# A change to a kernel

A Trainium2 kernel in Tile. Each change is traced through the code before it is run; then its result is given, and at the end why.

## The inputs

From the reference program:

~~~python
D_MODEL = 1024
BATCH = 1
SEQ = 1024
DEPTH = 1
N_MEM = 256
D_MIX = D_MODEL
ML_HEADS = 4
ML_DH = D_MIX // 2 // ML_HEADS
ML_W = ML_HEADS * ML_DH
ML_CHUNK = 64
CONV_W = 4
FX_HEADS = 8
FX_DH = (D_MIX - ML_W) // FX_HEADS
FX_W = FX_HEADS * FX_DH
Q_BLOCK = 128
X_HEADS = 4
X_DH = D_MODEL // X_HEADS
D_FF = 4 * D_MODEL
EPS = 1e-6
IN_SIZES = (2 * ML_W, ML_W, ML_W, ML_HEADS, ML_HEADS, FX_W, FX_W, FX_W, FX_HEADS)
IN_COLS = 4 * ML_W + 2 * ML_HEADS + 3 * FX_W + FX_HEADS
kernel_name = "hymba_mlstm_fox_hybrid"
_drawn_inputs = setup_inputs
def setup_inputs(seed: int = 0) -> dict:
    key = jax.random.key(seed)
    ks = jax.random.split(key, 24)
    f32 = jnp.float32
    def w(k, shape, fan_in):
        return jax.random.normal(k, shape, f32) * (fan_in ** -0.5)
    def gain(k, shape):
        return 1.0 + 0.1 * jax.random.normal(k, shape, f32)
    def small(k, shape):
        return 0.01 * jax.random.normal(k, shape, f32)
    return {
        "x": jax.random.normal(ks[0], (BATCH, SEQ, D_MODEL), f32),
        "mem": jax.random.normal(ks[1], (BATCH, N_MEM, D_MODEL), f32),
        "ln1": gain(ks[2], (DEPTH, D_MODEL)),
        "w_in": w(ks[3], (DEPTH, D_MODEL, IN_COLS), D_MODEL),
        "ml_conv_w": w(ks[4], (DEPTH, CONV_W, 2 * ML_W), CONV_W),
        "ml_conv_b": small(ks[5], (DEPTH, 2 * ML_W)),
        "ml_b_i": small(ks[6], (DEPTH, ML_HEADS)),
        "ml_b_f": 3.0 + 0.1 * jax.random.normal(ks[7], (DEPTH, ML_HEADS), f32),
        "ml_norm": gain(ks[8], (DEPTH, ML_W)),
        "fx_b_f": 3.0 + 0.1 * jax.random.normal(ks[9], (DEPTH, FX_HEADS), f32),
        "w_out": w(ks[10], (DEPTH, D_MIX, D_MODEL), D_MIX),
        "ln_x": gain(ks[11], (DEPTH, D_MODEL)),
        "ln_mem": gain(ks[12], (DEPTH, D_MODEL)),
        "w_xq": w(ks[13], (DEPTH, D_MODEL, D_MODEL), D_MODEL),
        "w_xkv": w(ks[14], (DEPTH, D_MODEL, 2 * D_MODEL), D_MODEL),
        "w_xo": w(ks[15], (DEPTH, D_MODEL, D_MODEL), D_MODEL),
        "ln2": gain(ks[16], (DEPTH, D_MODEL)),
        "w_ff1": w(ks[17], (DEPTH, D_MODEL, D_FF), D_MODEL),
        "w_ff2": w(ks[18], (DEPTH, D_FF, D_MODEL), D_FF),
        "ln_f": gain(ks[19], (D_MODEL,)),
    }
def setup_inputs(seed=0):
    import zlib
    import numpy as np
    out = dict(_drawn_inputs(seed))
    spreads = {}
    factors = {'ml_conv_b': 8.0,
     'ml_b_i': 64.0,
     'ml_b_f': 30.192,
     'fx_b_f': 31.696,
     'ln_x': 5.23,
     'ln_mem': 3.704}
    for name, (base, spread) in spreads.items():
        noise = np.random.default_rng([zlib.crc32(name.encode()), seed]).standard_normal(out[name].shape)
        drawn = base * np.exp(spread * noise) if base else spread * noise
        out[name] = __import__('jax').numpy.asarray(drawn.astype(out[name].dtype))
    for name, factor in factors.items():
        out[name] = (out[name] * factor).astype(out[name].dtype)
    return out
~~~

## The kernel

This version passes the check below. Parts that the changes do not touch are left out, as marked.

~~~python
from contextlib import ExitStack
import numpy as np
import concourse.bass as bass
import concourse.tile as tile
from concourse import mybir
from concourse._compat import with_exitstack
F32 = mybir.dt.float32
F32R = mybir.dt.float32r
AF = mybir.ActivationFunctionType
ALU = mybir.AluOpType
PSUM = bass.MemoryType.PSUM
DRAM = bass.MemoryType.DRAM
P = 128
T = 1024
TH = 512
D = 1024
KT = D // P
NM = 256
MLH = 4
FXH = 8
FXD = 64
XH = 4
DFF = 4096
KX = 1
CA, CB = {0: (2, 2), 1: (1, 2), 2: (1, 4)}[KX]
EPS = 1e-6
BIG = 1e30
def log1p_poly(degree=11):
    n = 400
    t = np.cos(np.pi * (np.arange(n) + 0.5) / n)
    x = (t + 1) / 2
    c = np.polynomial.chebyshev.Chebyshev.fit(x, np.log1p(x) / x, degree - 1, domain=[0, 1])
    return [float(v) for v in c.convert(kind=np.polynomial.Polynomial).coef[::-1]]
@with_exitstack
def hybrid_layer(ctx: ExitStack, tc: tile.TileContext, a: dict, out: bass.AP):
    nc = tc.nc
    v, s, g = nc.vector, nc.scalar, nc.gpsimd
    pool = ctx.enter_context(tc.tile_pool(name="sb", bufs=1))
    psum = ctx.enter_context(tc.tile_pool(name="ps", bufs=1, space=PSUM))
    dram = ctx.enter_context(tc.tile_pool(name="dr", bufs=1, space=DRAM))
    count = [0]
    def name(tag):
        count[0] += 1
        return f"{tag}_{count[0]}"
    def sb(tag, shape, bufs, dt=F32):
        return pool.tile(shape, dt, tag=tag, name=name(tag), bufs=bufs)
    def act(dt=F32R):
        return sb("act", [P, 8, TH], 7, dt)
    def quarters(dt=F32):
        t = act(dt).rearrange("p (i a) b -> p i (a b)", i=4)
        return [t[:, i] for i in range(4)]
    BUFS = dict(a=1, b=2, c=2, d=2, e=2, f=2, p=2, y=1)
    def w4(shape=(P, 1024), dt=F32):
        t = sb("w4", [P, 1024], 5, dt)[: shape[0]]
        return t.rearrange("p (a b) -> p a b", b=shape[2]) if len(shape) == 3 else t
    def z4():
        return sb("z4", [P, T + 3], 2)
    def w2(tag, n=512, dt=F32, p=P):
        return sb("r_" + tag, [P, 512], BUFS[tag], dt)[:p, :n]
    def col(tag, n=1, bufs=3):
        return sb("c_" + tag, [P, 8], bufs)[:, :n]
    PBUFS = dict(sc=3, mm=2, tp=2, ov=1)
    def ps_tile(tag):
        return psum.tile([P, 512], F32, tag=tag, name=name(tag), bufs=PBUFS[tag])
    def sc():
        return ps_tile("sc")
    def tp():
        return ps_tile("tp")
    def ov_():
        return ps_tile("ov")
    turn = [0]
    banks = ["mm", "tp"]
    def mm():
        tag = banks[turn[0] % len(banks)]
        turn[0] += 1
        return ps_tile(tag)
    def const(n, shape, dt=F32):
        return pool.tile(shape, dt, tag=n, name=n, bufs=1)
# ... lines 79 to 92 left out
    vec = const("vec", [P, a["vec"].shape[1]])
    def split(hi, lo, src, scale=None):
        if scale is None:
            s.activation(hi, src, AF.Copy)
            return v.tensor_tensor(out=lo, in0=src, in1=hi.bitcast(F32), op=ALU.subtract)
        else:
            s.activation(hi, src, AF.Copy, scale=scale)
            return v.scalar_tensor_tensor(out=lo, in0=src, scalar=scale, in1=hi.bitcast(F32), op0=ALU.mult, op1=ALU.subtract)
    aid = [v]
    spare = {}
    def rotate(*tags):
        spare[tags] = spare.get(tags, -1) + 1
        return w2(tags[spare[tags] % len(tags)])
    def weights(src, n=1024):
        return weight_parts(weight_load(src, n))
    def weight_load(src, n=1024):
        raw = sb("wr", [P, 1024], 2)[:, :n]
        load(raw, src)
        return raw
    def weight_parts(raw):
        n = raw.shape[1]
        hi = sb("wh", [P, 1024], 3, F32R)[:, :n]
        lo = sb("wl", [P, 1024], 3, F32R)[:, :n]
        parts = 2 if aid[0] is g else 1
        for i in range(parts):
            c = slice(i * n // parts, (i + 1) * n // parts)
            s.activation(hi[:, c], raw[:, c], AF.Copy)
        for i in range(parts):
            c = slice(i * n // parts, (i + 1) * n // parts)
            (v if i else aid[0]).tensor_tensor(out=lo[:, c], in0=raw[:, c], in1=hi[:, c].bitcast(F32), op=ALU.subtract)
        return hi, lo
    def mm3(ps, w, x, first, last, more=False):
        nc.tensor.matmul(ps, w[1], x[0], start=first, stop=False, skip_group_check=more)
        nc.tensor.matmul(ps, w[0], x[1], start=False, stop=False, skip_group_check=more)
        nc.tensor.matmul(ps, w[0], x[0], start=False, stop=last, skip_group_check=more)
    def both(pair, f):
        return f(pair[0]), f(pair[1])
    def rsqrt_cols(out_, sums, scale, n):
        var = col("var", n)
        v.tensor_scalar(out=var, in0=sums, scalar1=scale, scalar2=EPS, op0=ALU.mult, op1=ALU.add)
        y = col("y", n)
        g.tensor_tensor(out=y, in0=var, in1=half[:, :n], op=ALU.pow)
        t = col("t", n)
        v.tensor_tensor(out=t, in0=y, in1=y, op=ALU.mult)
        v.tensor_tensor(out=t, in0=t, in1=var, op=ALU.mult)
        v.tensor_scalar(out=t, in0=t, scalar1=-0.5, scalar2=1.5, op0=ALU.mult, op1=ALU.add)
        v.tensor_tensor(out=out_, in0=y, in1=t, op=ALU.mult)
    def spread(ps, cols, n):
        for t in range(n):
            nc.tensor.matmul(ps[:, t * P : (t + 1) * P], cols[:, t : t + 1].broadcast_to([P, P]), ident, start=True, stop=True)
    def sum_cols(ps, src, n):
        for t in range(n):
            nc.tensor.matmul(ps[:, t : t + 1], src[:, t * P : (t + 1) * P], ones, start=True, stop=True)
    def square_sum(acc, x, first, by=s, add=v):
        sq = acc if first else w2("c")[:, : x.shape[-1]]
        if by is s:
            s.activation(sq, x, AF.Square)
        else:
            by.tensor_tensor(out=sq, in0=x, in1=x, op=ALU.mult)
        if not first:
            add.tensor_tensor(out=acc, in0=sq, in1=acc, op=ALU.add)
    def rsqrt_row(acc, r, nt, parts=1, bank=None):
        bank = bank or ov_
        ps = bank()
        for t in range(nt):
            for e in range(parts):
                at = (e * nt + t) * P
                nc.tensor.matmul(ps[:, t : t + 1], acc[:, at : at + P], ones, start=e == 0, stop=e == parts - 1)
        rsqrt_cols(r, ps[:, :nt], 1.0 / D, nt)
        rb = bank()
        spread(rb, r, nt)
        return rb[:, : nt * P]
    row = const("row", [P, T])
    rcol = const("rcol", [P, 8])
    def proj(w, x, tiles, kn=KT, order=None, into=None):
        wv = both(w, lambda t: t.rearrange("p (k c) -> p k c", k=kn))
        for half, n in order or [(hf, n) for n in range(tiles) for hf in range(2)]:
            ps = mm() if into is None else into
            for k in range(kn):
                mm3(ps, both(wv, lambda t: t[:, k, n * P : (n + 1) * P]), both(x[half], lambda t: t[:, k]), k == 0, k == kn - 1)
            yield n, half, ps
    VEC = {}
    at = 0
    for n_, w_ in (("ln1", 8), ("ln_x", 8), ("ln_mem", 8), ("ln2", 8), ("ln_f", 8), ("conv_w", 32), ("conv_b", 8), ("ml_norm", 4), ("b_i", 1), ("b_f", 1)):
        VEC[n_] = at
        at += w_
    load(vec, a["vec"])
    kxd = dram.tile([XH, P, 2, 2, NM], F32, name="kxd")
    vxd = dram.tile([XH, P, 2, 2, NM], F32, name="vxd")
    hmd = dram.tile([P, 2, KT, NM], F32, name="hmd")
# ... lines 183 to 198 left out
    def mem_keys(hm, n):
        w = both(weights(a["w_xk"][n]), lambda t: t.rearrange("p (k c) -> p k c", k=KT))
        ps = mm()
        for k in range(KT):
            mm3(ps[:, :NM], both(w, lambda t: t[:, k]), (hm[:, 0, k], hm[:, 1, k]), k == 0, k == KT - 1)
        lo = w2("p", NM)
        with tc.high_priority():
            v.tensor_tensor(out=lo, in0=ps[:, :NM], in1=row_m, op=ALU.mult)
        hi = w2("p", NM, F32R)
        split(hi, lo.bitcast(F32R), lo)
        load(kxd[n // 2, :, 0, n % 2], hi.bitcast(F32))
        load(kxd[n // 2, :, 1, n % 2], lo)
    def mem_values(hm, hd):
        ws = [both(weights(a["w_xv"][hd, i]), lambda t: t.rearrange("p (k c) -> p k c", k=4)) for i in range(2)]
        for t in range(2):
            ps = mm()[:, :NM]
            for k in range(KT):
                x = (hm[:, 0, k, t * P : (t + 1) * P], hm[:, 1, k, t * P : (t + 1) * P])
                mm3(ps, x, both(ws[k // 4], lambda z: z[:, k % 4]), k == 0, k == KT - 1)
            o = w2("p", dt=F32R).rearrange("p (e c) -> p e c", e=2)
            with tc.high_priority():
                split(o[:, 0], o[:, 1], ps, rcol_m[:, t : t + 1])
            load(vxd[hd, :, :, t], o.bitcast(F32))
# ... lines 222 to 226 left out
    def mv_sink(t, c, ps):
        split(mv[0][:, t, c * 256 : c * 256 + 256], mv[1][:, t, c * 256 : c * 256 + 256], ps, rcol[:, t : t + 1])
    def load_x(hf, i):
        for k in range(4 * i, 4 * i + 4):
            load(xs[hf][k], a["x"][:, k, hf * TH : hf * TH + TH])
    def load_x(hf, k):
        load(xs[hf][k], a["x"][:, k, hf * TH : hf * TH + TH])
    raws = [sb("wr", [P, 1024], 2) for _ in range(2)]
# ... lines 235 to 243 left out
    ws = [(sb("wh", [P, 1024], 3, F32R), sb("wl", [P, 1024], 3, F32R)) for _ in range(2)]
    tiles = [[ps_tile(t)[:, 0:256] for t in ts] for ts in (("mm", "tp", "mm", "tp"), ("sc", "sc", "sc", "mm"))]
    accs = [w2("b") for _ in range(2)]
    def cut_x(hf, k):
        split(h[hf][0][:, k], h[hf][1][:, k], xs[hf][k], vec[:, VEC["ln1"] + k :][:, 0:1])
    def first_values(hf, k, t):
        w = both(ws[k // 4], lambda z: z[:, k % 4 * 256 : k % 4 * 256 + 256])
        mm3(tiles[hf][t], both(h[hf], lambda z: z[:, k, t * P : (t + 1) * P]), w, k == 0, k == KT - 1)
    def factors(hf):
        s.activation(row[:, hf * TH : hf * TH + TH], rsqrt_row(accs[hf], rcol[:, 4 * hf : 4 * hf + 4], 4), AF.Copy)
    for k in range(KT):
        c = slice(k % 4 * 256, k % 4 * 256 + 256)
        s.activation(ws[k // 4][0][:, c], raws[k // 4][:, c], AF.Copy)
        (g if k % 2 == 0 and k else v).tensor_tensor(out=ws[k // 4][1][:, c], in0=raws[k // 4][:, c], in1=ws[k // 4][0][:, c].bitcast(F32), op=ALU.subtract)
        cut_x(0, k)
        square_sum(accs[0], xs[0][k], k == 0, g if k % 2 else s)
        for t in range(4):
            first_values(0, k, t)
# ... lines 262 to 275 left out
    GW = 12
# ... lines 277 to 282 left out
    for hf in range(2):
        ps = mm()
        for k in range(KT):
            for p_ in (1, 0):
                nc.tensor.matmul(ps, wg[:, k], h[hf][p_][:, k], start=k == 0 and p_ == 1, stop=k == KT - 1 and p_ == 0)
        sl = slice(hf * TH, hf * TH + TH)
        for dst, q0, b in ((ii, 0, "b_i"), (lf, 64, "b_f")):
            t = w2("c", p=GW)
            s.activation(t, ps[q0 + 32 : q0 + 32 + GW], AF.Copy)
            v.tensor_tensor(out=t, in0=ps[q0 : q0 + GW], in1=t, op=ALU.add)
            v.tensor_tensor(out=t, in0=t, in1=row[:GW, sl], op=ALU.mult)
            v.tensor_scalar(out=dst[:, sl], in0=t, scalar1=vec[0:GW, VEC[b] : VEC[b] + 1], scalar2=None, op0=ALU.add)
    s.activation(e, lf, AF.Abs)
# ... lines 296 to 302 left out
    on = w4((GW, T))
# ... lines 304 to 314 left out
    rows = dram.tile([MLH, T], F32, name="rows")
# ... lines 316 to 318 left out
    for dst, src in ((gcol, rel), (emc, top)):
        tps = ov_()
        for j in range(8):
            nc.tensor.transpose(tps[:, j * MLH : (j + 1) * MLH], src[0:MLH, j * P : (j + 1) * P], ident[:MLH, :MLH])
        s.activation(dst.rearrange("p a b -> p (a b)"), tps[:, : 8 * MLH], AF.Copy if dst is gcol else AF.Exp, scale=1.0 if dst is gcol else -1.0)
    decay = dram.tile([2, 2, GW, T], F32, name="decay")
    cut = (w4(dt=F32R)[:GW], w4(dt=F32R)[:GW])
    for sign in range(2):
        split(cut[0], cut[1], cum, 1.0 - 2.0 * sign)
        for p_ in range(2):
            load(decay[sign, p_], cut[p_].bitcast(F32))
    def token_major(w_src, sink, cs=(0, 1)):
        for c in cs:
            ws = [both(weights(w_src[c, i]), lambda t: t.rearrange("p (k c) -> p k c", k=4)) for i in range(2)]
            for t in range(8):
                hf, tt = divmod(t, 4)
                ps = mm()[:, 0:256]
                for k in range(KT):
                    x = both(h[hf], lambda z: z[:, k, tt * P : (tt + 1) * P])
                    mm3(ps, x, both(ws[k // 4], lambda z: z[:, k % 4]), k == 0, k == KT - 1)
                sink(t, c, ps)
    def conv_silu(n, hi, lo):
        w = weights(a["w_in"][n])
        z = z4()
        g.memset(z[:, 0:3], 0.0)
        for _, hf, ps in proj(w, h, 1):
            v.tensor_tensor(out=z[:, 3 + hf * TH : 3 + hf * TH + TH], in0=ps, in1=row[:, hf * TH : hf * TH + TH], op=ALU.mult)
        y = z4()[:, :T]
        cw = VEC["conv_w"] + 4 * n
# ... lines 348 to 352 left out
        v.scalar_tensor_tensor(out=y, in0=t, scalar=1.0, in1=y, op0=ALU.add, op1=ALU.mult)
        split(hi, lo, y, 0.5)
    mix = dram.tile([2, 2, P, KT, TH], F32, name="mix")
    def ml_head(hd, q, k, og):
# ... lines 357 to 360 left out
        for hf in range(2):
# ... lines 362 to 366 left out
            for j in range(last + 1):
                d0 = max(0, j - 4 * hf)
                c0 = min(d0 * P, 256)
                sp = sc()
                ks = both(k, lambda z: z[:, j * P : (j + 1) * P])
                mm3(sp[:, c0:], ks, both(q, lambda z: z[:, hf * TH + c0 : hf * TH + TH]), True, True)
                wt = acc if j == 0 else w2("c")
                s.activation(wt[:, c0:], nmb[:, c0:], AF.Exp, bias=gcol[:, j, hd : hd + 1])
                if j >= 4 * hf:
# ... lines 376 to 380 left out
                if j:
                    g.tensor_tensor(out=acc[:, c0:], in0=wt[:, c0:], in1=acc[:, c0:], op=ALU.add)
                mm3(num[:, c0:], both(mv, lambda z: z[:, j, hd * P : (hd + 1) * P]), (wh[:, c0:], wl[:, c0:]), j == 0, j == last)
            nsb = w2("f")
            s.activation(nsb, num, AF.Copy)
# ... lines 386 to 410 left out
    fqk = dram.tile([2, 2, 4, P, T], F32, name="fqk")
    def fx_project(which, n):
        w = weights(a["w_in"][12 + 4 * which + n])
        for _, hf, ps in proj(w, h, 1):
            lo = w2("p")
            v.scalar_tensor_tensor(out=lo, in0=ps, scalar=1.0 if which else FXD ** -0.5, in1=row[:, hf * TH : hf * TH + TH], op0=ALU.mult, op1=ALU.mult)
            hi = w2("p", dt=F32R)
            split(hi, lo.bitcast(F32R), lo)
            load(fqk[which, 0, n, :, hf * TH : hf * TH + TH], hi.bitcast(F32))
            load(fqk[which, 1, n, :, hf * TH : hf * TH + TH], lo)
    fv = []
    def fv_sink(t, c, ps):
        if c == 0:
            if t == 4:
                fv.extend(z.rearrange("p (a b) -> p a b", b=P) for z in quarters(F32R))
            elif t < 4:
                fv.append(w4((P, FXH, P), F32R))
        o = fv[t][:, 4 * c : 4 * c + 4]
        split(o[:, :, 0:FXD], o[:, :, FXD:], ps.rearrange("p (h c) -> p h c", h=4), rcol[:, t : t + 1])
    def ml_project(hd):
        qk = quarters(F32R) if hd % 2 else [w4(dt=F32R) for _ in range(4)]
        q, k = qk[:2], qk[2:]
        conv_silu(hd, *q)
        conv_silu(MLH + hd, *k)
        og = w4()
        for _, hf, ps in proj(weights(a["w_in"][8 + hd]), h, 1):
            o = og[:, hf * TH : hf * TH + TH]
            v.tensor_tensor(out=o, in0=ps, in1=row[:, hf * TH : hf * TH + TH], op=ALU.mult)
            s.activation(o, o, AF.Tanh, scale=0.5)
        return q, k, og
# ... lines 441 to 457 left out
    def fx_load(hd):
        n, e = divmod(hd, 2)
        hs = stacks[hd % 2]
        rng = slice(e * FXD, e * FXD + FXD)
        lo_, up = slice(0, FXD), slice(FXD, P)
        for rows_, i, which, part in ((lo_, 0, 0, 0), (up, 0, 0, 1), (lo_, 1, 1, 0), (up, 1, 1, 0), (up, 2, 0, 0), (up, 3, 1, 1)):
            load(hs[rows_, i].bitcast(F32), fqk[which, part, n, rng, :])
        for at_, i, sign in ((0, 2, 0), (32, 3, 1)):
            load(hs[at_ : at_ + 2, i].bitcast(F32), decay[sign, :, MLH + hd, :])
    def fx_scores(hd, hf):
        qs, kh, qs2, kl = (stacks[hd % 2][:, i] for i in range(4))
        pt = act(F32).rearrange("p a b -> p (a b)").rearrange("p (i c) -> p i c", i=4)
        for d in range(4):
# ... lines 471 to 475 left out
            for e, (c0, c1, sp) in enumerate(parts):
                c2 = max(c1, c0 + 256)
                nc.tensor.matmul(sp[:, : c2 - c0], qs2[:, it], kl[:, c0:c2], start=True, stop=False)
                nc.tensor.matmul(sp[:, : c2 - c0], qs[:, it], kh[:, c0:c2], start=False, stop=c1 < wid)
                if c1 == wid:
                    nc.tensor.matmul(sp[:, c1 - c0 - P : c1 - c0], identb, causal, start=False, stop=True)
                v.tensor_reduce(out=mxs[:, e : e + 1], in_=sp[:, : c1 - c0], axis=mybir.AxisListType.X, op=ALU.max, negate=True)
            mx, den = mxs[:, 0:1], dens[:, 0:1]
            if hf:
# ... lines 485 to 513 left out
    x1d = dram.tile([2, P, KT, TH], F32, name="x1d")
    def mix_load(k0, k1, hf):
        t = act().rearrange("p (e k) c -> p e k c", e=2)
        for p_ in range(2):
            load(t[:, p_, : k1 - k0].bitcast(F32), mix[hf, p_, :, k0:k1])
        return [(t[:, 0, k], t[:, 1, k]) for k in range(k1 - k0)]
    def mix_tile(k, hf):
        t = z4()[:, :T].bitcast(F32R).rearrange("p (e c) -> p e c", e=2)
        for p_ in range(2):
            load(t[:, p_].bitcast(F32), mix[hf, p_, :, k])
        return t[:, 0], t[:, 1]
    def out_proj(w_src, src, hf, sink):
        kn = len(src)
        per = w_src.shape[2] // (kn * P)
        for n in range(KT):
            if n % per == 0:
                w = both(weights(w_src[n // per], kn * per * P), lambda t: t.rearrange("p (k c) -> p k c", k=kn))
            at_ = n % per * P
            ps = mm()
            for k in range(kn):
                mm3(ps, both(w, lambda t: t[:, k, at_ : at_ + P]), src[k], k == 0, k == kn - 1)
            sink(n, hf, ps)
    def half_sink(n, hf, ps):
        t = rotate("p", "a")
        load(t, a["x"][:, n, hf * TH : hf * TH + TH])
        with tc.high_priority():
            v.tensor_tensor(out=t, in0=ps, in1=t, op=ALU.add)
        load(x1d[hf, :, n], t)
# ... lines 542 to 547 left out
    MIXB = (6, 0)
    groups = [(hd, hf) for hd in range(FXH) for hf in range(2)]
    pts = {groups[0]: fx_scores(*groups[0])}
    for at, (hd, hf) in enumerate(groups):
        if at + 1 < len(groups):
            pts[groups[at + 1]] = fx_scores(*groups[at + 1])
        if hf and hd + 2 < FXH:
            fx_load(hd + 2)
        if (hd, hf) == MIXB:
            mix_ml.append(mix_load(0, MLH, 1))
        if hd % 2 == 0 and hf == 0:
            om = [w2("f"), w2("f")]
        fx_values(hd, hf, pts.pop((hd, hf)), om)
        if hd % 2:
            hi, lo = w2("y", dt=F32R), om[hf].bitcast(F32R)
            split(hi, lo, om[hf])
            load(mix[hf, 0, :, MLH + hd // 2], hi.bitcast(F32))
            load(mix[hf, 1, :, MLH + hd // 2], lo.bitcast(F32))
    aid[0] = g
    for n in range(8):
        mem_keys(hm, n)
    for n in range(XH):
        mem_values(hm, n)
    for hf in range(2):
        more = [mix_tile(k, hf) for k in range(MLH, MLH + KX)]
        out_proj(a["w_out_a"], mix_ml[hf] + more, hf, half_sink)
    aid[0] = v
    banks[:] = ["mm", "tp"]
    mix_fx = [mix_load(MLH + KX, KT, hf) for hf in range(2)]
    h2 = []
    mix_done = []
    for hf in range(2):
        hi, lo = act(), act()
        acc = w2("b")
        def full_sink(n, hf, ps):
            t = rotate("p", "d", "e")
            load(t, x1d[hf, :, n])
            v.tensor_tensor(out=t, in0=ps, in1=t, op=ALU.add)
            done = load(x1d[hf, :, n], t)
            if hf == 0 and n == KT - 1:
                mix_done.append(done)
            split(hi[:, n], lo[:, n], t, vec[:, VEC["ln_x"] + n :][:, 0:1])
            square_sum(acc, t, n == 0, add=g)
        out_proj(a["w_out_b"], mix_fx[hf], hf, full_sink)
        s.activation(row[:, hf * TH : hf * TH + TH], rsqrt_row(acc, col("r", 4), 4), AF.Copy)
        h2.append((hi, lo))
    def cross_head(hd, hf, oh, ol):
        kx, vx = w4(dt=F32R), w4(dt=F32R)
        load(kx.bitcast(F32), kxd[hd].rearrange("p e k c -> p (e k c)"))
        load(vx.bitcast(F32), vxd[hd].rearrange("p e m c -> p (e m c)"))
        kx, vx = (t.rearrange("p (e k c) -> p e k c", e=2, k=2) for t in (kx, vx))
        vx_parts = (vx[:, 0], vx[:, 1])
        q = []
        for kk in range(2):
            t = [rotate(*tags).bitcast(F32R) for tags in ((("b",), ("c",)), (("p",), ("a", "y")))[kk]]
            for _, _, ps in proj(weights(a["w_xq"][2 * hd + kk]), h2, 1, order=[(hf, 0)], into=sc()):
                qf = w2("f")
                v.scalar_tensor_tensor(out=qf, in0=ps, scalar=1.0 / 16.0, in1=row[:, hf * TH : hf * TH + TH], op0=ALU.mult, op1=ALU.mult)
                split(*t, qf)
            q.append(t)
        pts = [(w2("d", dt=F32R), w2("e", dt=F32R)) for _ in range(2)]
        pr = z4()[:, :T].rearrange("p (i c) -> p i c", i=4)
        den, rden, mxc = col("den", 4), col("rden", 4), col("mx", 4)
        sps = [sc().rearrange("p (i c) -> p i c", i=2) for _ in range(2)]
        for i in range(4):
            sp = sps[i // 2]
            for kk in range(2):
                mm3(sp[:, i % 2], both(q[kk], lambda z: z[:, i * P : (i + 1) * P]), (kx[:, 0, kk], kx[:, 1, kk]), kk == 0, kk == 1)
            if i % 2:
                v.tensor_reduce(out=mxc[:, i - 1 : i + 1], in_=sp, axis=mybir.AxisListType.X, op=ALU.max, negate=True)
        for i in range(4):
            s.activation(pr[:, i], sps[i // 2][:, i % 2], AF.Exp, bias=mxc[:, i : i + 1], accum_out=den[:, i : i + 1])
        v.reciprocal(rden, den)
        for i in range(4):
            g.tensor_scalar(out=pr[:, i], in0=pr[:, i], scalar1=rden[:, i : i + 1], scalar2=1.0, op0=ALU.mult, op1=ALU.mult)
        for m in range(2):
            ps = tp()
            for i in range(4):
                nc.tensor.transpose(ps[:, i * P : (i + 1) * P], pr[:, i, m * P : (m + 1) * P], ident)
            split(*pts[m], ps)
        for kk in range(2):
            n = 2 * hd + kk
            ov = ov_()
            for m in range(2):
                mm3(ov, both(vx_parts, lambda z: z[:, m, kk * P : (kk + 1) * P]), pts[m], m == 0, m == 1)
            split(oh[:, n], ol[:, n], ov)
    os_ = []
    for hf in range(2):
        oh, ol = act(), act()
        for hd in range(XH):
            cross_head(hd, hf, oh, ol)
        os_.append((oh, ol))
    x2d = dram.tile([P, KT // 2, 2, 2, TH], F32, name="x2d")
    banks[:] = ["mm", "tp"]
    room = [t[:, c : c + TH] for t in (w4() for _ in range(5)) for c in (0, TH)] + [w2(t) for t in ("d", "e", "f") * 2]
    ys, rbs = [room[:KT], room[KT:]], []
    for hf in range(2):
        y = ys[hf]
        acc = w2("b")
        for n in range(KT):
            for _, _, ps in proj(weights(a["w_xo"][n]), os_, 1, order=[(hf, 0)]):
                t = rotate("p", "y", "a")
                load(t, x1d[hf, :, n])
                v.tensor_tensor(out=y[n], in0=ps, in1=t, op=ALU.add)
                square_sum(acc, y[n], n == 0)
            load(x2d[:, n // 2, n % 2, hf], y[n])
        if hf == 0:
            rbs.append(rsqrt_row(acc, col("r", 4), 4))
    NB = 8
    ORDER = ("11", "t1", "t3", "t2", "21", "t4", "22")
    right = [dram.tile([7, P, 2, 2, TH], F32, name=f"right{b}") for b in range(NB - 1)]
    plain = dram.tile([4, P, 2, 2, TH], F32, name="plain")
    cycle = ("sc", "mm", "tp", "sc", "mm", "tp", "sc", "ov")
    def bank():
        turn[0] += 1
        return ps_tile(cycle[turn[0] % 8])
    def sub(out_, x, y, by=v):
        by.tensor_tensor(out=out_, in0=x, in1=y, op=ALU.subtract)
    def h_tile():
        t = act()
        return t[:, 0:4], t[:, 4:8]
    H = {c: h_tile() for c in ("11", "21")}
    def raw_pair(p_, n0, n1):
        raws = [sb("wr", [P, 1024], 2) if p_ % 2 else z4()[:, :1024] for _ in range(2)]
        for raw, n in zip(raws, (n0, n1)):
            load(raw, a["w_ff1"][n])
        return raws
    todo = [(b, k, 4 * b + k, 4 * b + 2 + k) for b in range(NB) for k in range(2)]
    H["22"] = h_tile()
    cuts = {}
    def left_up(p_, group):
        if group == 0:
            raws[p_] = raw_pair(p_, *todo[p_][2:])
        r1, r2 = raws[p_]
        x11, x12, x21, x22 = r1[:, :TH], r1[:, TH:], r2[:, :TH], r2[:, TH:]
        hi, lo = (sb(t, [P, 1024], 3, F32R) for t in ("wh", "wl"))
        split(hi, lo, (r1, r2, r1)[group])
        if group == 0:
            h22, l22 = (w2(t, dt=F32R) for t in ("bc" if p_ else "ay"))
            split(h22, l22, x22)
            cuts[p_, 6] = both((h22, l22), lambda t: t.rearrange("p (k c) -> p k c", k=4))
            sub(x11, x11, x21, g)
            g.tensor_tensor(out=x21, in0=x21, in1=x22, op=ALU.add)
            sub(x22, x22, x11, g)
            sub(x12, x12, x22, g)
        for e in range(2):
            cuts[p_, 2 * group + e] = both((hi, lo), lambda t: t[:, e * TH : e * TH + TH].rearrange("p (k c) -> p k c", k=4))
        if group == 2:
            del raws[p_]
    raws = {}
    RIGHTS = ("11", "21", "t1", "t2", "t3", "22", "t4")
    NP = len(todo)
    jobs = [(p_, i) for c in ((0, 1), (2,), (3,), (4,), (5, 6)) for p_ in range(2) for i in c]
    jobs += [(p_, i) for p_ in range(2, NP - 2) for i in range(7)]
    jobs += [(p_, i) for i in range(7) for p_ in range(NP - 2, NP)]
    first = {}
    for at, (p_, i) in enumerate(jobs):
        if i < 6:
            first.setdefault((p_, i // 2), at)
    prep = sorted(first, key=first.get)
    LEAD = 7
    def prepare(at):
        while prep and first[prep[0]] <= at + LEAD:
            left_up(*prep.pop(0))
    def cut_h(c, hf, ks=range(4)):
        k0 = 4 if c in ("21", "22", "t2", "t4") else 0
        for k in ks:
            ins = split(H[c][0][:, k], H[c][1][:, k], ys[hf][k0 + k])
        return ins
    def scale_h(hf, ks):
        for k in ks:
            v.scalar_tensor_tensor(out=ys[hf][k], in0=ys[hf][k], scalar=vec[:, VEC["ln2"] + k : VEC["ln2"] + k + 1], in1=rbs[hf], op0=ALU.mult, op1=ALU.mult)
    scale_h(0, range(4))
    cut_h("11", 0)
    scale_h(0, range(4, 8))
    cut_h("21", 0)
    prepare(2 - LEAD)
    H.update({c: h_tile() for c in ("t1", "t2", "t3", "t4")})
    parts = [[ys[hf][4 * i + k] for k in range(4)] for i in range(2) for hf in range(2)]
    def start_up():
        for k, (y11, y12, y21, y22) in enumerate(zip(*parts)):
            scale_h(1, (k,))
            sub(y11, y12, y11)
            ins = cut_h("t1", 0, (k,))
        prepare(0)
        for k, (y11, y12, y21, y22) in enumerate(zip(*parts)):
            with tc.issue_after(ins.ins):
                scale_h(1, (4 + k,))
            cut_h("22", 1, (k,))
            sub(y12, y22, y12, g)
            sub(y22, y22, y11, g)
            cut_h("t2", 1, (k,))
        cut_h("t3", 1)
        for k, (y11, y12, y21, y22) in enumerate(zip(*parts)):
            sub(y21, y21, y22, g)
        cut_h("t4", 0)
    def squared(x, y):
        s.activation(x, y, AF.Relu)
        s.activation(x, x, AF.Square)
    class Pair:
        def __init__(self, p_):
            self.p_ = p_
            self.u = {}
        def add(self, out_, ps, x):
            v.tensor_tensor(out=out_, in0=ps, in1=x, op=ALU.add)
        def run(self, i, l):
            r = H[RIGHTS[i]]
            if i in (0, 2, 3):
                ps = bank()
                setattr(self, {0: "a", 2: "c", 3: "b"}[i], ps)
            ps = self.a if i < 2 else self.c if i in (2, 5) else self.b
            for k in range(4):
                mm3(ps, both(l, lambda t: t[:, k]), both(r, lambda t: t[:, k]), i in (0, 2, 3) and k == 0, k == 3, True)
            u = self.u
            if i == 0:
                self.p1 = w2("p")
                s.activation(self.p1, ps, AF.Copy)
            elif i == 1:
                u["11"] = rotate("a", "y") if self.p_ > 1 else row[:, TH * self.p_ :][:, :TH]
                squared(u["11"], ps)
            elif i == 3:
                u["12"] = w2("f")
                self.add(u["12"], ps, self.p1)
            elif i == 4:
                t = w4()
                u["22"], self.t1 = t[:, :TH], t[:, TH:]
                self.add(u["22"], ps, self.p1)
                self.add(u["22"], self.c, u["22"])
                squared(u["22"], u["22"])
            elif i == 5:
                self.add(u["12"], ps, u["12"])
                squared(u["12"], u["12"])
            elif i == 6:
                u["21"] = self.p1
                self.add(u["21"], ps, u["21"])
                squared(u["21"], u["21"])
    def put(dst, x):
        hi = rotate("d", "e").bitcast(F32R)
        split(hi, x.bitcast(F32R), x)
        load(dst[0], hi.bitcast(F32))
        load(dst[1], x)
    def put_right(b, k, pair):
        u11, u12, u21, u22 = (pair.u[c] for c in ("11", "12", "21", "22"))
        t1 = pair.t1
        to = lambda c: [right[b][ORDER.index(c), :, p_, k] for p_ in range(2)]
        t = {}
        def one():
            sub(t1, u12, u11)
            put(to("11"), u11)
        def two():
            x = w4()
            t[2], t[4] = x[:, :TH], x[:, TH:]
            sub(t[2], u22, t1)
            sub(u12, u22, u12, g)
            put(to("t1"), t1)
        def four():
            sub(t[4], t[2], u21)
            put(to("22"), u22)
        return [one, two, lambda: put(to("t3"), u12), four, lambda: put(to("21"), u21), lambda: put(to("t2"), t[2]), lambda: put(to("t4"), t[4])]
    def put_plain(k, pair):
        f = lambda i, hf: lambda: put([plain[2 * i + k, :, p_, hf] for p_ in range(2)], pair.u[f"{i + 1}{hf + 1}"])
        return [f(i, hf) for hf in range(2) for i in range(2)]
    rbs.append(rsqrt_row(acc, col("r", 4), 4, bank=sc))
    start_up()
    pairs = {}
    later = []
    for at, (p_, i) in enumerate(jobs):
        prepare(at)
        if later:
            later.pop(0)()
        pair = pairs.setdefault(p_, Pair(p_))
        pair.run(i, cuts.pop((p_, i)))
        if i == 6:
            b, k = todo[p_][:2]
            later += put_right(b, k, pair) if b < NB - 1 else put_plain(k, pair)
            del pairs[p_]
    for f in later:
        f()
    after = [None]
    def left(src):
        q = sb("wr", [P, 1024], 2)
        after[0] = load(q, src)
        q = q.rearrange("p (q c) -> p q c", q=4)
        q21, q11, q12, q22 = (q[:, i] for i in range(4))
        sums = z4()[:, :1024].rearrange("p (q c) -> p q c", q=4)
        s1, s2, s3, s4 = (sums[:, i] for i in range(4))
        for o, x, y, op in ((s1, q21, q22, ALU.add), (s2, s1, q11, ALU.subtract), (s3, q11, q21, ALU.subtract), (s4, s2, q12, ALU.subtract)):
            g.tensor_tensor(out=o, in0=x, in1=y, op=op)
        hq, lq = (w4(dt=F32R)[:, :768].rearrange("p (q c) -> p q c", q=3) for _ in range(2))
        split(hq, lq, q[:, 1:])
        hs, ls = (sb(t, [P, 1024], 3, F32R).rearrange("p (q c) -> p q c", q=4) for t in ("wh", "wl"))
        split(hs, ls, sums)
        f = lambda hi, lo, i: both((hi, lo), lambda t: t[:, i].rearrange("p (k c) -> p k c", k=2))
        return {1: f(hq, lq, 0), 2: f(hq, lq, 1), 3: f(hs, ls, 3), 4: f(hq, lq, 2), 5: f(hs, ls, 0), 6: f(hs, ls, 1), 7: f(hs, ls, 2)}
    SEVEN = (1, 5, 7, 6, 2, 4, 3)
    def rights(b, at):
        t = act()
        n = min(2, 7 - at)
        for e in range(n):
            load(t[:, 4 * e : 4 * e + 4].bitcast(F32), right[b][at + e].rearrange("p e k c -> p (e k) c"))
        return {SEVEN[at + e]: (t[:, 4 * e : 4 * e + 2], t[:, 4 * e + 2 : 4 * e + 4]) for e in range(n)}
    x2 = []
    def x2_load(m):
        if m % 2 == 0:
            x2.append(act(F32).rearrange("p (m i h) c -> p m i h c", m=2, i=2))
        load(x2[m // 2][:, m % 2], x2d[:, m])
    steps = [(b, m) for b in range(NB - 1) for m in range(4)]
    r = {}
    r.update(rights(0, 0))
    r.update(rights(0, 2))
    x2_load(0)
    r.update(rights(0, 4))
    r.update(rights(0, 6))
    lefts = left(a["w_ff2q"][0, 0])
    def distances(op, m):
        x = x2[m // 2][:, m % 2]
        for i, hf in ((0, 1), (1, 0)):
            g.tensor_tensor(out=x[:, i, hf], in0=x[:, i, hf], in1=x[:, 1, 1], op=op)
    for at, (b, m) in enumerate(steps):
        now = lefts
        if m == 0:
            r_now, r = r, {}
        if at + 1 < len(steps):
            b1, m1 = steps[at + 1]
            lefts = left(a["w_ff2q"][b1, m1])
        with tc.issue_after(after[0].ins):
            if at < 3:
                x2_load(at + 1)
            if b + 1 < NB - 1:
                for i in ((), (), (0,), (2, 4, 6))[m]:
                    r.update(rights(b + 1, i))
        if b == 0:
            distances(ALU.subtract, m)
        x = x2[m // 2][:, m % 2]
        x11, x12, x21, x22 = (x[:, i, j] for i in range(2) for j in range(2))
        held = {}
        for i, of, y, op in ((1, 1, x22, ALU.add), (5, 5, x22, ALU.add), (7, 7, x22, ALU.add), (6, 6, x22, ALU.add), (2, 1, x11, ALU.add), (4, 5, x21, ALU.subtract), (3, 7, x12, ALU.subtract)):
            if of == i:
                held[of] = bank()
            ps = held[of]
            for k in range(2):
                mm3(ps, both(now[i], lambda t: t[:, k]), both(r_now[i], lambda t: t[:, k]), of == i and k == 0, k == 1, True)
            v.tensor_tensor(out=y, in0=y, in1=ps, op=op)
        if b == NB - 2:
            distances(ALU.add, m)
    us = []
    for i in range(2):
        t = act()
        for e in range(2):
            load(t[:, 4 * e : 4 * e + 4].bitcast(F32), plain[2 * i + e].rearrange("p e h c -> p (e h) c"))
            us.append(both((0, 2), lambda z: t[:, 4 * e + z : 4 * e + z + 2].rearrange("p h c -> p (h c)")))
    w = {}
    ends = []
    def finish(acc, hf, c0, wid, parts):
        rb = rsqrt_row(acc, col("r", wid // P), wid // P, parts, bank)
        at_ = slice(hf * TH + c0, hf * TH + c0 + wid)
        s.activation(row[:, at_], rb, AF.Copy)
        for k in range(0, KT, 2):
            y = x2[k // 4][:, k // 2 % 2, :, hf, c0 : c0 + wid]
            by, rb_ = (v, rb) if k < (6 if c0 else 4 if hf else 0) else (g, row[:, at_])
            by.tensor_tensor(out=y, in0=y, in1=rb_.rearrange("p (o c) -> p o c", o=1).broadcast_to([P, 2, wid]), op=ALU.mult)
            load(out[:, k : k + 2, hf * TH + c0 : hf * TH + c0 + wid], y)
    for hf, c0, c1, order in ((0, 0, TH, range(KT)), (1, 0, 256, range(KT)), (1, 256, TH, (6, 7, 4, 5, 2, 3, 0, 1))):
        wid = c1 - c0
        parts = 1 if wid == TH else 2
        acc = w2("b")
        for n in order:
            if n // 2 not in w:
                w[n // 2] = both(weights(a["w_ff2"][n // 2]), lambda t: t.rearrange("p (k c) -> p k c", k=4))
            ps = bank()[:, :wid]
            for k in range(4):
                mm3(ps, both(w[n // 2], lambda t: t[:, k, (n % 2) * P : (n % 2 + 1) * P]), both(us[k], lambda t: t[:, hf * TH + c0 : hf * TH + c1]), k == 0, k == 3)
            y = x2[n // 4][:, n // 2 % 2, n % 2, hf, c0:c1]
            v.tensor_tensor(out=y, in0=ps, in1=y, op=ALU.add)
            if n == order[-1] and parts == 2:
                s.activation(acc[:, wid:], y, AF.Square)
            else:
                square_sum(acc[:, :wid], y, n == order[0])
            s.activation(y, y, AF.Copy, scale=vec[:, VEC["ln_f"] + n :][:, 0:1])
            if hf == 0 or c0 == 0 and n < 2:
                if n % 2:
                    del w[n // 2]
            if ends and n == order[1]:
                finish(*ends.pop())
        ends.append((acc, hf, c0, wid, parts))
    finish(*ends.pop())
def _layout(i):
    f = lambda n: np.asarray(i[n])
    fm = lambda x: np.ascontiguousarray(x.T.reshape(8, 128, -1).transpose(1, 0, 2))
    vc = lambda x: x.reshape(-1, 128).T
    w_in = f("w_in")[0]
    o = np.cumsum([0, 1024, 512, 512, 4, 4, 512, 512, 512, 8])
    part = lambda n: w_in[:, o[n] : o[n + 1]]
    stat = lambda w, c=128: np.ascontiguousarray(w.reshape(w.shape[0] // 128, 128, w.shape[1] // c, c).transpose(2, 1, 0, 3)).reshape(w.shape[1] // c, 128, -1)
    mov = lambda w: np.ascontiguousarray(w.reshape(2, 4, 128, -1, 256).transpose(3, 0, 2, 1, 4)).reshape(-1, 2, 128, 1024)
    quarters = lambda w: np.ascontiguousarray(w.reshape(2, 2, 128, -1, 2, 128)[[0, 0, 1, 1], :, :, :, [1, 0, 0, 1]].transpose(3, 2, 0, 1, 4)).reshape(-1, 128, 1024)
    pad = lambda x: np.pad(x, (0, 128 - x.size))[:, None]
    vec = np.concatenate(
        [vc(f(n).reshape(-1)) for n in ("ln1", "ln_x", "ln_mem", "ln2", "ln_f")]
        + [f("ml_conv_w")[0].reshape(4, 8, 128).transpose(2, 1, 0).reshape(128, 32)]
        + [vc(f("ml_conv_b")[0]), vc(f("ml_norm")[0]), pad(f("ml_b_i")[0]), pad(np.concatenate([f("ml_b_f")[0], f("fx_b_f")[0]]))],
        axis=1,
    )
    xkv = f("w_xkv")[0]
    return {
        "x": fm(f("x")[0]),
        "mem": fm(f("mem")[0]),
        "vec": np.ascontiguousarray(vec),
        "w_gate": np.ascontiguousarray(np.concatenate([part(3), part(4), part(8)], axis=1).reshape(8, 128, 16).transpose(1, 0, 2)),
        "w_in": np.concatenate([stat(part(n)) for n in (0, 2, 5, 6)]),
        "w_mv": mov(part(1)),
        "w_fv": mov(part(7)),
        "w_out_a": stat(f("w_out")[0][: 128 * (MLH + KX)], 128 * CA),
# ... lines 961 to 969 left out
def kernel(**inputs):
    import concourse.bacc as _bacc
    from concourse.bass_utils import run_bass_kernel_spmd as _run
    arrays = _layout(inputs)
    nc = _bacc.Bacc("TRN2", target_bir_lowering=False, num_devices=1)
    aps = {n: nc.dram_tensor(n, x.shape, mybir.dt.from_np(x.dtype), kind="ExternalInput").ap() for n, x in arrays.items()}
    out = nc.dram_tensor("out", [P, KT, T], F32, kind="ExternalOutput").ap()
    with tile.TileContext(nc, schedule_with_timeline_sim=True) as tc:
        hybrid_layer(tc, aps, out)
    r = _run(nc, [arrays], core_ids=[0])
    y = r.results[0]["out"]
    return np.ascontiguousarray(y.transpose(2, 1, 0)).reshape(1, T, D)
~~~

## The check

Each version is built for the chip and then run in the instruction-level simulator with its race detector on. The run must end, and the outputs must be finite and agree with the reference within bounds. A version can fail by a data race, a semaphore race, a deadlock, NaN or inf, wrong values, a read of memory that it has not written, or a refusal by the build. The simulator fills memory that was never written with NaN and refuses most reads of bytes that still belong to an earlier tile. Tile gives a tile its slot at its first write; tiles of one tag take their slots in the order in which the code first writes them, while other ready work may be reordered; a deadlock over slots is found when the kernel is built.

## Change 1, to the kernel above

~~~diff
--- before.py
+++ after.py
@@ -685,25 +685,28 @@
         if group == 0:
             h22, l22 = (w2(t, dt=F32R) for t in ("bc" if p_ else "ay"))
             split(h22, l22, x22)
-            cuts[p_, 6] = both((h22, l22), lambda t: t.rearrange("p (k c) -> p k c", k=4))
+            cuts[p_, 4] = both((h22, l22), lambda t: t.rearrange("p (k c) -> p k c", k=4))
             sub(x11, x11, x21, g)
             g.tensor_tensor(out=x21, in0=x21, in1=x22, op=ALU.add)
             sub(x22, x22, x11, g)
             sub(x12, x12, x22, g)
         for e in range(2):
-            cuts[p_, 2 * group + e] = both((hi, lo), lambda t: t[:, e * TH : e * TH + TH].rearrange("p (k c) -> p k c", k=4))
+            cuts[p_, ((1, 2), (5, 6), (7, 3))[group][e]] = both((hi, lo), lambda t: t[:, e * TH : e * TH + TH].rearrange("p (k c) -> p k c", k=4))
         if group == 2:
             del raws[p_]
     raws = {}
-    RIGHTS = ("11", "21", "t1", "t2", "t3", "22", "t4")
+    RIGHTS = {1: "11", 2: "21", 5: "t1", 6: "t2", 3: "22", 7: "t3", 4: "t4"}
     NP = len(todo)
-    jobs = [(p_, i) for c in ((0, 1), (2,), (3,), (4,), (5, 6)) for p_ in range(2) for i in c]
-    jobs += [(p_, i) for p_ in range(2, NP - 2) for i in range(7)]
-    jobs += [(p_, i) for i in range(7) for p_ in range(NP - 2, NP)]
+    both_of = lambda p_: [(q_, i) for i in RIGHTS for q_ in (p_, p_ + 1)]
+    jobs = both_of(0)
+    for p_ in range(2, NP - 2):
+        jobs += [(p_, 1)] + ([(p_ - 1, 4)] if p_ > 2 else []) + [(p_, i) for i in (5, 2, 6, 3, 7)]
+    jobs += [(NP - 2, 1), (NP - 3, 4)] + both_of(NP - 2)[1:]
+    GROUP = {1: 0, 2: 0, 5: 1, 6: 1, 7: 2, 3: 2}
     first = {}
     for at, (p_, i) in enumerate(jobs):
-        if i < 6:
-            first.setdefault((p_, i // 2), at)
+        if i in GROUP:
+            first.setdefault((p_, GROUP[i]), at)
     prep = sorted(first, key=first.get)
     LEAD = 7
     def prepare(at):
@@ -752,32 +755,33 @@
             v.tensor_tensor(out=out_, in0=ps, in1=x, op=ALU.add)
         def run(self, i, l):
             r = H[RIGHTS[i]]
-            if i in (0, 2, 3):
-                ps = bank()
-                setattr(self, {0: "a", 2: "c", 3: "b"}[i], ps)
-            ps = self.a if i < 2 else self.c if i in (2, 5) else self.b
+            at_ = {1: "a", 2: "a", 5: "c", 3: "c", 6: "b", 7: "b", 4: "b"}[i]
+            if i in (1, 5, 6):
+                setattr(self, at_, bank())
+            ps = getattr(self, at_)
             for k in range(4):
-                mm3(ps, both(l, lambda t: t[:, k]), both(r, lambda t: t[:, k]), i in (0, 2, 3) and k == 0, k == 3, True)
+                mm3(ps, both(l, lambda t: t[:, k]), both(r, lambda t: t[:, k]), i in (1, 5, 6) and k == 0, k == 3, True)
             u = self.u
-            if i == 0:
+            if i == 1:
                 self.p1 = w2("p")
                 s.activation(self.p1, ps, AF.Copy)
-            elif i == 1:
+            elif i == 2:
                 u["11"] = rotate("a", "y") if self.p_ > 1 else row[:, TH * self.p_ :][:, :TH]
                 squared(u["11"], ps)
-            elif i == 3:
-                u["12"] = w2("f")
-                self.add(u["12"], ps, self.p1)
-            elif i == 4:
+            elif i == 5:
                 t = w4()
                 u["22"], self.t1 = t[:, :TH], t[:, TH:]
                 self.add(u["22"], ps, self.p1)
-                self.add(u["22"], self.c, u["22"])
-                squared(u["22"], u["22"])
-            elif i == 5:
+            elif i == 6:
+                u["12"] = w2("f")
+                self.add(u["12"], ps, self.p1)
+            elif i == 3:
                 self.add(u["12"], ps, u["12"])
                 squared(u["12"], u["12"])
-            elif i == 6:
+            elif i == 7:
+                self.add(u["22"], ps, u["22"])
+                squared(u["22"], u["22"])
+            elif i == 4:
                 u["21"] = self.p1
                 self.add(u["21"], ps, u["21"])
                 squared(u["21"], u["21"])
@@ -817,7 +821,7 @@
             later.pop(0)()
         pair = pairs.setdefault(p_, Pair(p_))
         pair.run(i, cuts.pop((p_, i)))
-        if i == 6:
+        if i == 4:
             b, k = todo[p_][:2]
             later += put_right(b, k, pair) if b < NB - 1 else put_plain(k, pair)
             del pairs[p_]
~~~

### Trace

**Step 1. The hunks.**
- `left_up`: re-keys `cuts` by product number; tags `wh`, `wl`, `a`, `y`, `b`, `c` keep their shapes.
- `RIGHTS`, `both_of`, `jobs`, `GROUP`, `first`: new job order; pair p's job 4 moves behind job 1 of pair p+1. Touches the timing of every tag that the jobs use.
- `Pair.run`: PSUM tiles `a`, `c`, `b` are picked by product number; `u["22"]` and `t1` (tag `w4`) are now first written at job 5, `u["12"]` (tag `r_f`) at job 6.
- Main loop: `later` grows after job 4 instead of job 6.

**Step 2. Do left and right operands still match?** Old i=0..6 paired W11·11, W12·21, S1·t1, S2·t2, S3·t3, S4·22, W22·t4. The new keys `((1, 2), (5, 6), (7, 3))` give group 2's halves S3 to 7 and S4 to 3. `RIGHTS` has 7:"t3", 3:"22", and `cuts[p_, 4]` (W22) meets "t4". All seven agree.

**Step 3. Are the sums right?**
- a: P1, then P1+P2, giving u11.
- c: P5; `u["22"]` = P5+P1. Job 3 adds P3, so u12 = P6+P1+P5+P3.
- b: P6, then job 7 adds P7 so u22 = P5+P1+P6+P7, then job 4 gives u21 = P6+P7+P4+P1.

The old code reaches the same sums. Starts sit on 1, 5, 6, the first matmul in each bank, as the Trainium skill's PSUM page requires: the first matmul of a group clears the written-bits and the rest accumulate.

**Step 4. Are the jobs complete?** `both_of(0)` has 14; p=2 has 6; p=3..13 have 7 each, 77; then 2; then 13. The total is 112 = 16·7. Every `cuts.pop` finds one key, and groups 0, 1, 2 of a pair keep that order in `prep` (jobs 1, 5, 3 in the middle).

**Step 5. PSUM slots.** `cycle` reuses a bank eight allocations later, and a pair takes three. For a middle pair from p=5 on, a_p follows c_{p-3}, c_p follows b_{p-3}, b_p follows a_{p-2}: all finished earlier. The interleaved ends hold six. No cycle here.

**Step 6. `wh`/`wl` and `b`/`c`.** The fourth `wh` tile waits for jobs (0,1) and (0,2), which do not need it. In the middle, g0 of p+1 waits for (p,2). h22 of p+1 waits for (p-1,4), which depends on nothing in `left_up` of p+1. Near the end, p15g1 waits for (14,2) and p14g2 for (15,2). These tags alone make no cycle.

**Step 7. How far does `later` lag?** Each job pops one item before it runs; a `put_right` list is [one, two, t3, four, 21, t2, t4].
- After (0,4): 7 items. (1,4) pops one, then 6+7 = 13.
- From (2,1) through (2,4) there are 8 jobs: 5 remain, plus 7 is 12.
- From there to (3,4): (3,5),(3,2),(3,6),(3,3),(3,7),(4,1),(3,4), 7 pops; 5+7 = 12 again, and so on to (13,4).

So after (13,4) the list is [t3, four, 21, t2, t4] of pair 12, then all seven of pair 13.

**Step 8. Tag `r_p`, two slots, middle pairs.** `self.p1 = w2("p")` lives until the put of u21, since `u["21"] = self.p1`. At (p+2,1), p1 of p and p+1 are both live, so p1_{p+2} waits for put 21 of pair p, which comes later in the code. Is this a cycle? Put 21 of p overwrites u21 in place, so it must follow `sub(t[4], t[2], u21)` in `four`. That needs X_p, the `w4` tile taken in `two`, popped before (p+1,4). The `w4` tiles written before it are U_{p+1} (job (p+1,5)) and older. U_{p+1} needs p1_{p+1}, not p1_{p+2}. The chain runs backwards in p and ends; reordering of ready work satisfies it.

**Step 9. The same tag at the last two pairs.** Jobs after (13,4), with the item popped before each:
(15,1) t3_12; (14,2) four_12; (15,2) 21_12; (14,5) t2_12; (15,5) t4_12; (14,6) one_13; (15,6) two_13; (14,3) t3_13; (15,3) four_13; (14,7) 21_13.

p1_14 takes the slot of p1_12. p1_15, written at (15,1), must have the slot of p1_13 or p1_14; p1_14 becomes u21_14, is written at (14,4) and put later still. Both routes must be followed.

Route through p1_13:
- p1_15 waits for put 21 of pair 13.
- That put waits for four_13, whose `t[4]` half reads u21_13.
- four_13 reads `t[2]`, written by two_13 into X_13 (`x = w4()`).
- X_13 is first written in the code before (15,6); U_15 (`t = w4()` at i == 5) is first written at (15,5), one job earlier. Tiles of one tag get their first writes in code order, so X_13 waits for U_15's first write.
- U_15's first write is `self.add(u["22"], ps, self.p1)`, which reads p1_15.

p1_15 waits for p1_15.

**Step 10. Can the other slot break it?** p1_14 is released after its own put from `put_plain`, which follows (14,4). (14,4) needs b_14 from jobs 6 and 7, and its put's `rotate("d", "e")` tiles come after pair 13's puts in those tags: both bufs of each turn over in code order behind put 21 of pair 13. That route rejoins the same cycle. Five `w4` slots do not help, as the order and not the count holds X_13 back.

**Step 11. Did the earlier order avoid it?** U was taken at old i=4. With 12 items after (13,6), two_13 was the seventh, popped before (14,3), ahead of U_14 and U_15. X_13 therefore came first. Moving U to job 5 while the lag of `later` stayed reversed that order.

**Step 12. Remaining tags.** `r_f`: u12_{p+2} at (p+2,6) follows put t3 of p, popped before (p+2,5). `a`/`y`: put 11 of p precedes (p+2,2). Both close. All operands keep legal engines and memories.

**Step 13. Weighing.** Arithmetic, indices and PSUM hold. The slot cycle among p1_15, X_13 and U_15 depends on no timing, so it should appear on every schedule, at the build. The forecast is a deadlock over slots.

Verdict before the run: it deadlocks (chance of passing: 4 in 100).

### Result

The version deadlocked.

~~~text
DeadlockException: Deadlock detected!
Tile r_p_2197_11748 (needed by I-11749, InstActivation from kernel.py::767) is waiting for a slot of tag 'r_p' of pool 'sb' (bufs=2); all of that tag's slots are held by r_p_2165_11532, r_p_2190_11701.
Tile act_2233_12043 (needed by I-12044, InstDMACopy from kernel.py::851) is waiting for a slot of tag 'act' of pool 'sb' (bufs=7); all of that tag's slots are held by act_1828_9259, act_1829_9260, act_1844_9319, act_1845_9320, act_2230_12035, act_2231_12038, act_2232_12041.
Tile wr_2251_12134 (needed by I-12135, InstDMACopy from kernel.py::833) is waiting for a slot of tag 'wr' of pool 'sb' (bufs=2); all of that tag's slots are held by wr_2235_12048, wr_2241_12063.
Tile wh_2245_12074 (needed by I-12076, InstActivation from kernel.py::96) is waiting for a slot of tag 'wh' of pool 'sb' (bufs=3); all of that tag's slots are held by wh_2170_11561, wh_2198_11750, wh_2239_12059.
If the tiles on a line above must be live at the same time, raise bufs= for their tag or give some of them another tag.
  line 981, in kernel: with tile.TileContext(nc, schedule_with_timeline_sim=True) as tc:
~~~

## Trying a fix

Step 9 found this cycle: `r_p_2197` is p1_15, needed by the `AF.Copy` at line 767; `r_p_2165` and `r_p_2190` are p1_13 and p1_14. The `act`, `wr` and `wh` lines follow from it. The repair must first write X_13 before U_15.

~~~diff
--- before.py
+++ after.py
@@ -818,6 +818,7 @@
     for at, (p_, i) in enumerate(jobs):
         prepare(at)
-        if later:
-            later.pop(0)()
+        for _ in range(2 if p_ >= NP - 2 else 1):
+            if later:
+                later.pop(0)()
         pair = pairs.setdefault(p_, Pair(p_))
         pair.run(i, cuts.pop((p_, i)))
~~~

Double pops begin at (14,1). `two` of pair 13 then runs before (15,2), so X_13 precedes U_14 and U_15, and put 21_13 no longer needs p1_15. Only finished pairs are drained; `d`, `e` and `w4` keep their counts, and the middle pairs are unchanged. The remaining risk is a fault in the closing phase that the deadlock hid. The sums were already sound, so passing is likely. Chance of passing: 88 in 100.

The patched version passed the check.

The run confirms the cure, though not on a chip; it tests no part alone. The job order stays; what goes is the limit of one deferred item per job at the jobs of pairs 14 and 15. Job (13,4), which follows (14,1), still pops one. "The repair must first write X_13 before U_15" is false: moving p1_15 off `r_p` would also break the cycle. "the middle pairs are unchanged" holds for their jobs only: the puts of pairs 12 and 13 come earlier, all but the first put of pair 12.

## Why change 1 failed

The deciding rule is given with the check: tiles of one tag are first written in code order. So X_13 cannot pass U_15, and p1_15 waits on itself. The slot of p1_14 gives no way out: the put of u21_14 draws the same tag of `rotate("d", "e")` as pair 13's t4 put, queues behind it, and that put reads X_13. In the passing kernel `w4()` stood at i == 4, and `two` of pair 13 came before (14,3).

On a chip. The build stops while the instructions are being ordered, so no program exists and nothing reaches a chip.

The trace in hindsight. The forecast was right. Step 9 decided it, and the message's lack of a `w4` line fits step 13's cycle, in which order and not count holds X_13 back.

Step 6, "p14g2 for (15,2)", is false: any free slot serves, and by name count wh_2170, still held, is likely pair 15's group 0.

Step 10, "both bufs of each turn over in code order behind put 21", is false: that put draws one tag; t2 and t4 together draw both and read X_13. Pair 14's u21 put draws the tag of t4, so the step's conclusion holds.

Step 9, "one job earlier", is loose: (14,6) also lies between (15,5) and (15,6). The order it states is right.

Step 12, "popped before (p+2,5)" and "put 11 of p precedes (p+2,2)", fails for p=13 in the failing version: t3_13 pops before (14,3), after (15,6); one_13 before (14,6), after (15,2). In the patched version both statements hold there too.

The result settles the doubts of steps 9 and 10 at the last pairs.

To carry over. When a reorder moves a tile's first write ahead of deferred work that draws the same tag, recount the deferred queue at the interleaved last trips, and check whether the moved write needs a slot which that deferred work must free.
